# A change to a kernel

A Trainium2 kernel in raw Bass. Each change is traced through the code before it is run; then its result is given, and at the end why.

## The inputs

From the reference program:

~~~python
D_MODEL = 1024
BATCH = 1
SEQ = 512
DEPTH = 2
N_EVEN = (DEPTH + 1) // 2
N_ODD = DEPTH // 2
A_HEADS = 8
HEAD_DIM = 64
A_WIDTH = A_HEADS * HEAD_DIM
ATTN_BLOCK = 128
B_WIDTH = D_MODEL // 2
B_BLOCKS = 8
B_BLOCK_DIM = B_WIDTH // B_BLOCKS
CONV_WIDTH = 4
RG_C = 8.0
IN_AB = 3 * A_WIDTH + A_HEADS + 2 * B_WIDTH
C_WIDTH = 2 * D_MODEL
C_GROUPS = 8
C_GROUP_DIM = C_WIDTH // C_GROUPS
C_CHUNK = 128
MEM_LEN = 256
X_HEADS = 4
X_HEAD_DIM = D_MODEL // X_HEADS
N_GROUPS = 4
EXPERTS_PER_GROUP = 8
N_EXPERTS = N_GROUPS * EXPERTS_PER_GROUP
TOP_K = 2
D_EXPERT = D_MODEL // 2
EPS = 1e-6
kernel_name = "hybrid_fox_rglru_gmlp_hmoe"
~~~

The reference program's inputs, by name, type and shape:

~~~text
x: float32 [1, 512, 1024]
mem: float32 [1, 256, 1024]
norm_mix: float32 [2, 1024]
norm_cross: float32 [2, 1024]
norm_mem: float32 [2, 1024]
norm_ffn: float32 [2, 1024]
ab_w_in: float32 [1, 1024, 2568]
ab_f_bias: float32 [1, 8]
ab_q_gain: float32 [1, 64]
ab_k_gain: float32 [1, 64]
ab_conv_w: float32 [1, 4, 512]
ab_conv_b: float32 [1, 512]
ab_wa: float32 [1, 8, 64, 64]
ab_ba: float32 [1, 512]
ab_wx: float32 [1, 8, 64, 64]
ab_bx: float32 [1, 512]
ab_lambda: float32 [1, 512]
ab_w_out: float32 [1, 1024, 1024]
c_w_in: float32 [1, 1024, 4096]
c_b_in: float32 [1, 4096]
c_v_gain: float32 [1, 2048]
c_w_s: float32 [1, 8, 128, 128]
c_b_s: float32 [1, 8, 128]
c_w_out: float32 [1, 2048, 1024]
x_wq: float32 [2, 1024, 1024]
x_wkv: float32 [2, 1024, 2048]
x_wo: float32 [2, 1024, 1024]
x_q_gain: float32 [2, 256]
x_k_gain: float32 [2, 256]
moe_wg: float32 [2, 1024, 4]
moe_bg: float32 [2, 4]
moe_we: float32 [2, 1024, 32]
moe_be: float32 [2, 32]
moe_w_gate: float32 [2, 32, 1024, 512]
moe_w_up: float32 [2, 32, 1024, 512]
moe_w_down: float32 [2, 32, 512, 1024]
~~~

## The kernel

This version passes the check below. Parts that the changes do not touch are left out, as marked.

~~~python
from contextlib import ExitStack
import concourse.bass as bass
from concourse import mybir
F32 = mybir.dt.float32
F32R = mybir.dt.float32r
U32 = mybir.dt.uint32
I32 = mybir.dt.int32
ACT = mybir.ActivationFunctionType
ALU = mybir.AluOpType
AX = mybir.AxisListType
P = 128
D = 1024
KD = D // P
T = 512
TM = T // P
MEM = 256
MM = MEM // P
# ... lines 18 to 23 left out
X_HEADS, X_DIM = 4, 256
# ... lines 25 to 59 left out
def dense_plan():
    plan, unit = {}, 0
    for layer in range(LAYERS):
        dense = ([("in", 10), ("out", 4)] if layer % 2 == 0 else [("cin", 16), ("cout", 8)])
        for name, units in dense + [("kv", 6), ("xq", 4), ("kv3", 2), ("xo", 4)]:
# ... lines 65 to 98 left out
def first_step(name, layer, c):
    return STEP0["kv3", layer] if (name, c) == ("kv", 3) else STEP0[name, layer] + steps_of(name) * c
def round_plan():
    names, half = [], {}
    for l in range(LAYERS):
        names += [("nmix", l, m) for m in range(TM)]
        if l % 2 == 0:
# ... lines 106 to 112 left out
            names += [("out", l, 1)] + [("nmem", l, m) for m in range(MM)]
            half.update({("out", l, 1): 0, ("nmem", l, 0): 1, ("nmem", l, 1): 1})
        else:
            names += [("cin", l, 0), ("rrow", l, 0)] + [("cin", l, c) for c in range(1, 8)]
            names += [("mix", l, 0), ("cout", l, 0), ("cout", l, 1)] + [("nmem", l, m) for m in range(MM)]
# ... lines 118 to 120 left out
        names += [("kv", l, 0), ("ncross", l, 0), ("kv", l, 1), ("ncross", l, 1), ("kv", l, 2), ("ncross", l, 2), ("ncross", l, 3)]
        names += [("xq", l, 0), ("xkT", l, 0), ("xkT", l, 1), ("xq", l, 1)]
        names += [("kv", l, 3)]
        half.update({("nmix", l, m): l for m in range(TM)})
        half.update({("ncross", l, m): 0 if m == 1 else 1 for m in range(TM)})
        half.update({("kv", l, 0): 1, ("kv", l, 1): 0, ("kv", l, 2): 1, ("xkT", l, 0): 1, ("xkT", l, 1): 1})
        names += [("xo", l, c) for c in range(2)]
        half.update({("xq", l, 0): 0, ("xq", l, 1): 1, ("kv", l, 3): 0, ("xo", l, 0): 0, ("xo", l, 1): 1})
# ... lines 129 to 137 left out
    return {name: i for i, name in enumerate(names)}, half, nth
# ... lines 139 to 141 left out
DENSE = ("in", "out", "cin", "cout", "kv", "xq", "xo")
# ... lines 143 to 148 left out
GAIN_OF = {"in": "mix", "cin": "mix", "kv": "mem", "kv3": "mem", "xq": "cross"}
PACK = {}
PACKED = 0
for _name, _parts, _shape in (("fbias", A_HEADS, (1,)), ("qg", A_DIM, (1,)), ("kg", A_DIM, (1,)),
                              ("convw", P, (4, CONV)), ("convb", P, (4,)), ("bab", P, (4,)), ("bxb", P, (4,)),
                              ("lam", P, (4,)), ("xqg", P, (LAYERS, 2)), ("xkg", P, (LAYERS, 2)),
# ... lines 155 to 161 left out
def program(nc, A, out):
    ctx = ExitStack()
    with ctx:
# ... lines 165 to 171 left out
        def sb(name, shape, dt=F32, over=None, skip=0):
            if over is None:
                off = at[0]
                at[0] += -(-width(shape) // 32) * 32
            else:
                off = spot[over][0] + skip
                assert skip + width(shape) <= spot[over][1], (name, over)
            spot[name] = (off, width(shape))
            return nc.alloc_sbuf_tensor_at(name, shape, dt, offset=off)
        def sem(name):
            return ctx.enter_context(nc.semaphore(name))
        x = sb("x", [P, TM, D])
        ring = sb("ring", [P, RING, UNIT])
        split_buf = sb("split_buf", [P, 2 * STAGE * 512])
        wh = sb("wh", [P, STAGE, 512], F32R, over="split_buf")
        wl = sb("wl", [P, STAGE, 512], F32R, over="split_buf", skip=STAGE * 2048)
        slot6 = sb("slot6", [P, UNIT], over="split_buf")
# ... lines 189 to 197 stand in the diff
        ones = sb("ones", [P, P], F32R)
        causal = sb("causal", [P, P], F32R)
        identr = sb("identr", [P, P], F32R)
        ckey = sb("ckey", [P, TM * A_HEADS])
        iota = sb("iota", [P, SLOTS])
        ids = sb("ids", [P, EXPERTS])
        fold = sb("fold", [2 * ROUTES, ROUTES])
        halfp = sb("halfp", [P, 32])
        columns_of = sb("columns_of", [P, 8])
        onecol, slot_no = columns_of[:, 0:1], columns_of[:, 1:3]
        wcol = columns_of[:, 4:6]
        ss = sb("ss", [P, 32])
# ... lines 210 to 222 left out
        extra = sb("extra", [P, 16384])
        small = sb("small", [P, PACKED])
        assert at[0] <= nc.sbuf_usable_end, (at[0], nc.sbuf_usable_end)
        junk = sb("junk", [P, D], over="work")
        prob = sb("prob", [P, 4, MEM], over="work")
# ... lines 228 to 237 left out
        xqg, xkg, gcol, ub, vg, rbias = sm("xqg"), sm("xkg"), sm("gcol"), sm("ub"), sm("vg"), sm("rbias")
# ... lines 239 to 248 left out
        E = 1024
# ... lines 250 to 259 left out
        pt2 = sb("pt2", [P, PT_COLS], over="nat")
        pt3 = sb("pt3", [P, PT_COLS], over="extra", skip=56 * E)
        negcr = sb("negcr", [P, T], F32R, over="nat", skip=5 * E)
# ... lines 263 to 265 left out
        qn = sb("qn", [P, TM, A_W], over="nat")
        xcT = sb("xcT", [P, 4, T], over="gain")
        iT = sb("iT", [P, 4, T], over="extra", skip=16 * E)
        aT = sb("aT", [P, 4, T], over="gain")
# ... lines 270 to 274 left out
        assert at[0] <= nc.sbuf_usable_end, (at[0], nc.sbuf_usable_end)
        v1 = sb("v1", [P, TM, C_W], over="extra", skip=0)
        uT = sb("uT", [P, 16, T], over="extra", skip=32 * E)
        gh = sb("gh", [P, 16, T], F32R, over="acts")
        gl = sb("gl", [P, 16, T], F32R, over="extra", skip=32 * E)
        vbias = sb("vbias", [P, 2048], over="nat")
        wsT = sb("wsT", [P, C_GROUPS, P], over="wblk")
        wsn = sb("wsn", [P, C_GROUPS, P], over="extra", skip=28 * 1024)
        bs = sb("bs", [P, C_GROUPS, P], over="work", skip=4096)
        gt = sb("gt", [P, 2, T], over="work")
        vjunk = sb("vjunk", [P, T], over="extra", skip=36 * E)
        mem = sb("mem", [P, MM, D], over="nat")
        mem_junk = sb("mem_junk", [P, D], over="wblk")
# ... lines 288 to 296 stand in the diff
        gmax = sb("gmax", [P, TM], over="extra", skip=21 * E)
        gbest = sb("gbest", [P, TM, 4], over="extra", skip=21 * E + 128)
        gcode = sb("gcode", [P, TM, 4], over="extra", skip=21 * E + 256)
        gtop = sb("gtop", [P, TM], over="extra", skip=21 * E + 384)
        ge = sb("ge", [P, TM, 4], over="extra", skip=21 * E + 448)
        gee = sb("gee", [P, TM, 4], over="extra", skip=21 * E + 512)
        gw = sb("gw", [P, TM, 1], over="extra", skip=21 * E + 576)
        goff = sb("goff", [P, TM, 4], over="extra", skip=21 * E + 640)
        em8 = sb("em8", [P, TM, 8], over="extra", skip=21 * E + 832)
        ei8 = sb("ei8", [P, TM, 8], U32, over="extra", skip=22 * E)
        w01 = sb("w01", [P, TM, 2], over="extra", skip=22 * E + 128)
        ed = sb("ed", [P, TM, 1], over="extra", skip=22 * E + 192)
        ex = sb("ex", [P, TM, 1], over="extra", skip=22 * E + 256)
# ... lines 310 to 321 left out
        yh = sb("yh", [P, D], F32R, over="acts", skip=0)
        yl = sb("yl", [P, D], F32R, over="acts", skip=4 * E)
# ... lines 324 to 336 left out
        tabw = sb("tabw", [P, EXPERTS, TM, 4], F32R, over="nat")
# ... lines 338 to 342 left out
        xnl = sb("xnl", [P, TM, D], F32R, over="extra", skip=32 * E)
        xnh = sb("xnh", [P, TM, D], F32R, over="extra", skip=48 * E)
        ps = ctx.enter_context(nc.psum_tensor("ps", [P, 8, 512], F32))
# ... lines 346 to 350 left out
        consts_ready = sem("consts_ready")
        params = sem("params_loaded")
        x_loaded = [sem(f"x_loaded{m}") for m in range(TM)]
        squares = sem("squares")
        norm_rstd = sem("norm_rstd")
        var_ready, rstd_ready = sem("var_ready"), sem("rstd_ready")
        hi_ready = sem("hi_ready")
        sq_ready, sq_used = sem("sq_ready"), sem("sq_used")
        heads_ready = sem("heads_ready")
        res_added = sem("res_added")
        out_stored = sem("out_stored")
        S = {n: sem(n) for n in (
# ... lines 363 to 369 stand in the diff
            "h_ready hT_done hT_ready yh_ready y_split mixed y_added half_down half_mixed half_out"
        ).split()}
        over_full = [sem(f"over_full{l}") for l in range(LAYERS)]
        over_step = [sem(f"over_step{l}") for l in range(LAYERS)]
        chain, achain, pchain = sem("dve_chain"), sem("act_chain"), sem("pool_chain")
        settled = sem("settled")
        block = ctx.enter_context(nc.Block())
        x_in = A["x"].rearrange("b (m p) d -> p (b m) d", p=P)
        x_out = out.rearrange("b (m p) d -> p (b m) d", p=P)
        mem_in = A["mem"].rearrange("b (m p) d -> p (b m) d", p=P)
        IN_COL = [0, A_W, 3 * A_W + A_HEADS, 2 * A_W, 3 * A_W + A_HEADS + B_W]
        def kcols(w, c0, n):
            return w[:, c0:c0 + n].rearrange("(k p) n -> p k n", p=P)
        def dense_unit(name, l, u):
            if name == "cout":
                c, part = divmod(u, 4)
                return kcols(A["c_w_out"][0], 512 * c, 512)[:, 4 * part:4 * part + 4], 512
            c = u // 2
            w, col = {"in": (A["ab_w_in"][0], IN_COL[c % 5]),
                      "out": (A["ab_w_out"][0], 512 * c),
                      "cin": (A["c_w_in"][0], 512 * ((c + 4) % 8)),
                      "kv": (A["x_wkv"][l], 512 * c),
# ... lines 392 to 398 left out
        def expert_unit(l, q, j):
            stage, p = divmod(j, 2)
# ... lines 401 to 412 left out
            return mine.rearrange("p (k n) -> p k n", n=cols)
        def thin_view(part):
            return thin_w[:, 0:KD * 2 * ROUTES].rearrange("p (k n) -> p k n", n=2 * ROUTES)[:, :, part * ROUTES:(part + 1) * ROUTES]
        def by_row(v):
            return v.rearrange("p (c k) -> p k c", k=KD)
        def half_by_row(v, c):
            return by_row(v)[:, :, 64 * c:64 * (c + 1)]
        def half_row(v, c):
            return v.rearrange("p (k c) -> p k c", k=KD)[:, :, 64 * c:64 * (c + 1)]
        def after(eng, s, n):
            if not isinstance(n, int) or n > 0:
                eng.wait_ge(s, n)
# ... lines 425 to 430 stand in the diff
            return 4 * HALF[name] + (TURN_BANK[name[:2]][name[2]] if name[:2] in TURN_BANK else 0)
        def round_done(eng, name):
            if name[0] in DENSE:
                eng.wait_ge(w_used, first_step(*name) + steps_of(name[0]))
            else:
                eng.wait_ge(acc_done, PLAIN[name] + 1)
            return first_bank(name)
        def took(name):
            return taken[HALF[name]]
        def wait_taken(eng, name):
            eng.wait_ge(taken[HALF[name]], NTH[name] + 1)
        def all_taken(eng, next_name):
# ... lines 443 to 447 left out
        def gain_of_step(t):
            for (name, l), t0 in STEP0.items():
                if t0 <= t < t0 + STEPS * PLAN[name, l][1]:
                    if name not in GAIN_OF:
                        return None
                    at_ = (KINDS.index(GAIN_OF[name]) * LAYERS + l) * KD + (t - t0) % KD
# ... lines 454 to 467 left out
        def split_lo(dve, pos, upto):
            for t in range(pos, upto):
# ... lines 470 to 472 left out
                if g is None:
                    dve.tensor_tensor(wl[:, t % STAGE, :], ring[:, SLOT[unit], 512 * s:512 * (s + 1)],
                                      wh[:, t % STAGE, :].bitcast(F32), ALU.subtract).then_inc(wl_ready, 1)
                else:
                    dve.scalar_tensor_tensor(out=wl[:, t % STAGE, :], in0=ring[:, SLOT[unit], 512 * s:512 * (s + 1)], scalar=g,
                                             in1=wh[:, t % STAGE, :].bitcast(F32), op0=ALU.mult, op1=ALU.subtract)\
                       .then_inc(wl_ready, 1)
            return max(pos, upto)
        def unit_of_step(t):
            for key, t0 in STEP0.items():
                if t0 <= t < t0 + STEPS * PLAN[key][1]:
                    return PLAN[key][0] + (t - t0) // STEPS, (t - t0) % STEPS
            raise AssertionError(t)
        N_STEPS = _steps
        items_x = [(h, i) for h in range(X_HEADS) for i in range(TM)]
        N_ITEMS = len(items_x)
        SCORES, SCORE_BANK, PT_BANK, Q_BANK, O_BANK = 3, (2, 0, 1), (4, 7), (2, 3, 2, 3, 3, 3, 3, 3), 5
# ... lines 490 to 498 left out
        @block.sync
        def _(sp):
            def free_slot(unit, l):
                user = USED_BY[unit]
                if user is not None:
                    dense, moe = units_before(user + 1)
                    if dense > units_before(user)[0]:
                        sp.wait_ge(wl_ready, STEPS * dense)
                    else:
                        sp.wait_ge(stage_used, (moe + 1) // 2)
                elif SLOT[unit] == RING:
                    sp.wait_ge(w_used, STEPS * units_before(unit)[0])
# ... lines 511 to 518 stand in the diff
                    sp.wait_ge(S["o_done"], X_HEADS * (l + 1))
                elif SLOT[unit] in (RING + 5, ONCE):
                    sp.wait_ge(acc_done, PLAIN["route", l, 0] + 1)
            def load_dense(name, l, u):
                free_slot(u, l)
                src, cols = dense_unit(name, l, u - PLAN[name, l][0])
                sp.dma_start(slot(u, cols), src).then_inc(ring_full[SLOT[u]], 16)
            sp.dma_start(x[:, 0, :], x_in[:, 0, :]).then_inc(x_loaded[0], 16)
            load_dense("in", 0, 0)
            for m in range(1, TM):
                sp.dma_start(x[:, m, :], x_in[:, m, :]).then_inc(x_loaded[m], 16)
            for (name, l), (u0, n) in PLAN.items():
                if name != "moe":
# ... lines 532 to 534 left out
                for q in range(PAIRS):
                    for j in range(2 * STAGES):
# ... lines 537 to 539 left out
                        sp.dma_start(slot(u, cols), src).then_inc(ring_full[SLOT[u]], 16)
                if l + 1 < LAYERS:
                    load_dense("cin", l + 1, PLAN["cin", l + 1][0])
                sp.wait_ge(S["tab_ready"], l + 1)
                n = sp.value_load(mosti[0:1, 0:1], min_val=0, max_val=T)
                with sp.If(n > CAP):
                    with sp.Fori(1, PASSES) as c:
                        with sp.If(n > c * CAP):
                            sp.wait_ge(stage_used, STAGES * PAIRS * (l + 1))
                            with sp.Fori(0, PAIRS) as e:
                                for part, k in enumerate((0, 10, 12)):
                                    sp.wait_ge(over_step[l], c * (OVER * PAIRS) + e * OVER + (1 - OVER * PAIRS + k))
                                    for j in range(4):
                                        src, cols = expert_unit(l, e, 4 * part + j)
                                        sp.dma_start(slot(u0 + OVER_AT[j], cols), src).then_inc(over_full[l], 16)
                            sp.wait_ge(over_step[l], c * (OVER * PAIRS) + 1)
                            settle(sp)
                        sp.nop()
                sp.nop()
            for m in range(TM):
                sp.wait_ge(S["half_out"], TM * (LAYERS - 1) + m + 1)
                sp.dma_start(x_out[:, m, 0:512], x[:, m, 0:512]).then_inc(out_stored, 16)
            sp.wait_ge(out_stored, 2 * 16 * TM)
        @block.tensor
        def _(pe):
# ... lines 565 to 568 left out
            def dense(name, l, c, hi, lo, flip=False, rows=TM, ready=None, between={}, k0=0, lead=None):
                b = begin((name, l, c))
                steps = steps_of(name)
                t0 = first_step(name, l, c)
                def step(k, tiles):
                    for m in tiles:
                        for i, (w, a) in enumerate(((wh, hi), (wl, hi), (wh, lo))):
                            flags = dict(start=(k == 0 and i == 0), stop=(k == steps - 1 and i == 2))
                            if flip:
                                mm = pe.matmul(ps[:, b + m, 0:T], w[:, (t0 + k) % STAGE, m * P:(m + 1) * P],
                                               a[:, k, :], **flags)
                            else:
                                mm = pe.matmul(ps[:, b + m, :], a[:, (k + k0) % steps, m * P:(m + 1) * P],
                                               w[:, (t0 + k) % STAGE, :], **flags)
                    return mm
                if lead:
                    for m in range(rows):
                        for k in range(STAGE):
                            lead(m, k)
                            pe.wait_ge(wl_ready, t0 + k + 1)
# ... lines 589 to 591 left out
                for k in range(STAGE if lead else 0, steps):
                    if k in between:
                        between[k]()
                    pe.wait_ge(wl_ready, t0 + k + 1)
# ... lines 596 to 639 left out
            def thin_f(l):
                b = begin(("f", l, 0))
                pe.wait_ge(S["small_lo"], 1)
                for k in range(KD):
                    for i, (part, a) in enumerate(((0, ah), (1, ah), (0, al))):
# ... lines 645 to 712 left out
            def fox(l):
# ... lines 714 to 729 left out
                def tops(r):
                    def run():
                        b = begin(("top", l, r))
                        if r == 0:
                            wait_taken(pe, ("kT", l, 0))
                            pe.wait_ge(S["c_rows"], 1)
                        g, tiles = TOPS[r]
                        for t, i in enumerate(tiles):
# ... lines 738 to 741 left out
                        for t, i in enumerate(tiles):
# ... lines 743 to 756 left out
                def scores(u):
                    g, j = FOX_UNITS[u]
                    n = T - j * P
                    if u >= 2:
                        pe.wait_ge(S["fe_done"], 2 * (u - 1))
# ... lines 762 to 768 left out
                    mm.then_inc(S["fs_done"], 1)
                def values(u):
                    g, j = FOX_UNITS[u]
                    pe.wait_ge(S["fe_done"], 2 * (u + 1))
                    if j == 0 and g >= 2:
                        pe.wait_ge(S["fo_copied"], g - 1)
# ... lines 775 to 780 left out
                    if j == TM - 1:
                        mm.then_inc(S["fo_done"], 1)
# ... lines 783 to 807 left out
                dense("out", l, 0, ah, al, k0=4,
                      ready=lambda k: pe.wait_ge(S["rec_lo"], k + 1) if k < 4 else pe.wait_ge(S["fo_lo"], k - 3))
                pe.wait_ge(S["fo_copied"], A_PAIRS)
                dense("out", l, 1, ah, al, k0=4, between={5: lambda: norm_T("nmem", l, range(MM))})
            def gmlp(l):
# ... lines 813 to 843 left out
                dense("cout", l, 1, gh, gl, between={6: lambda: norm_T("nmem", l, range(MM))})
            def cross(l):
                nc = lambda m: lambda: norm_T("ncross", l, [m])
                dense("kv", l, 0, mh, ml, rows=MM)
                dense("kv", l, 1, mh, ml, rows=MM, between={2: nc(0)})
                dense("kv", l, 2, mh, ml, rows=MM, between={2: nc(1), 6: nc(2)})
                n0 = (2 if l == 0 else 6)
                def k_turn(r):
                    def run():
                        pe.wait_ge(heads_ready, n0 + 2)
                        b = begin(("xkT", l, r))
                        for j in range(4):
                            for m in range(MM):
                                mm = pe.transpose(ps[:, b + j, m * P:(m + 1) * P],
                                                  xkn[:, m, (4 * r + j) * P:(4 * r + j + 1) * P], ident[:, :])
                        mm.then_inc(acc_done, 1)
                    return run
                dense("xq", l, 0, ah, al, lead=tile_ready("ncross", l, {(1, 0): 3}), between={4: k_turn(0), 6: k_turn(1)})
                dense("xq", l, 1, ah, al)
                t0, h0, q0 = N_ITEMS * l, X_HEADS * l, KD * l
# ... lines 864 to 882 stand in the diff
                    if n >= 2:
                        pe.wait_ge(S["pt_copied"], t0 + n - 1)
                    for j in range(MM):
                        mm = pe.transpose(ps[:, PT_BANK[n % 2], j * P:(j + 1) * P], prob[:, n % 4, j * P:(j + 1) * P],
                                          ident[:, :])
                    mm.then_inc(S["pt_done"], 1)
                def values(h):
                    pe.wait_ge(S["pt_copied"], t0 + TM * (h + 1))
                    if h:
                        pe.wait_ge(S["o_copied"], 2 * (h0 + h))
                    for half in range(2):
                        for j in range(MM):
                            mm = pe.matmul(ps[:, O_BANK + half, :],
                                           xv[:, j, h * X_DIM + half * P:h * X_DIM + (half + 1) * P], ptX[h % 2][:, j, :],
                                           start=(j == 0), stop=(j == MM - 1))
                    mm.then_inc(S["o_done"], 1)
# ... lines 899 to 903 left out
                dense("kv", l, 3, mh, ml, rows=MM, between={1: turns(0, 1), 5: turns(2, 3)})
                scores(0)
                half_taken(pe, ("xo", l, 0), 0)
                for n in range(1, SCORES):
                    scores(n)
                half_taken(pe, ("xo", l, 0), 1)
                for n in range(N_ITEMS):
                    if n + SCORES < N_ITEMS:
                        scores(n + SCORES)
                    if n + 1 < N_ITEMS:
# ... lines 914 to 918 left out
                def heads_out(h):
                    return lambda: pe.wait_ge(S["o_copied"], 2 * (h0 + h + 1))
                def first():
                    pe.wait_ge(S["p_done"], t0 + N_ITEMS)
                    heads_out(0)()
                def last_values():
                    values(X_HEADS - 1)
                    heads_out(1)()
                dense("xo", l, 0, ah, al, between={0: first, 1: lambda: transposes(N_ITEMS - 1), 2: last_values, 4: heads_out(2),
                                                   6: heads_out(3)})
                dense("xo", l, 1, ah, al, between={5: lambda: first_turns(l)})
            def gather(b, bank, block):
                n = filled(b)
                for kk in range(2):
                    k = 2 * block + kk
                    for m in range(TM):
                        for i, a in enumerate((xnh, xnl)):
                            mm = pe.matmul(by_expert(ps[:, bank, kk * 256:(kk + 1) * 256], n), a[:, m, k * P:(k + 1) * P],
# ... lines 937 to 948 left out
            def mix_half(q, m, bank, half):
                for i, a in enumerate((yh, yl)):
# ... lines 951 to 983 left out
            def experts(l):
# ... lines 985 to 1003 left out
                def first_gathers():
                    pe.wait_ge(S["xn_hi"], 2 * TM * (l + 1))
                    def add_half(a, low, m, block):
                        bank = FIRST_BANKS[block]
                        for kk in range(2):
                            k = 2 * block + kk
                            mm = pe.matmul(ps[:, bank, kk * 256:(kk + 1) * 256], a[:, m, k * P:(k + 1) * P],
                                           oh[:, 0, m, :], start=(m == 0 and not low and kk == 0),
                                           stop=(m == TM - 1 and low and kk == 1))
# ... lines 1013 to 1067 left out
                def last_mix(q):
                    pe.wait_ge(S["selT_ready"], q0 + q + 1)
                    pe.wait_ge(S["y_added"], 4 * (q0 + q))
                    for half in range(2):
                        pe.wait_ge(S["y_split"], 2 * (q0 + q) + half + 1)
                        for m in range(TM):
                            for i, a in enumerate((yh, yl)):
# ... lines 1075 to 1117 left out
                with pe.If(n > CAP):
                    pe.wait_ge(S["y_added"], TM * PAIRS * (l + 1))
                    with pe.Fori(1, PASSES) as c:
                        with pe.If(n > c * CAP):
                            with pe.Fori(0, PAIRS) as e:
# ... lines 1123 to 1126 left out
                                for k in range(KD):
                                    for m in range(TM):
                                        for i, a in enumerate((xnh, xnl)):
# ... lines 1130 to 1174 left out
        def _(act):
            pos = [0]
            links = [0]
            def link(ins):
                links[0] += 1
                ins.then_inc(achain, 1)
                act.wait_ge(achain, links[0])
            def split(key, c, between=None):
                first = first_step(*key, c)
                for s in sorted(between or {}):
                    pos[0] = split_hi(act, pos[0], first + s)
                    between[s]()
                pos[0] = split_hi(act, pos[0], first + steps_of(key[0]))
# ... lines 1188 to 1190 left out
            def tile_square(kind, src, m, throwaway):
# ... lines 1192 to 1194 left out
                act.activation(throwaway[:, :], src[:, m, :], ACT.Square, scale=float(D) ** -0.5,
# ... lines 1196 to 1212 left out
            def mem_squares(l):
                act.wait_ge(S["mem_loaded"], 16 * (l + 1))
                for m in range(MM):
# ... lines 1216 to 1224 left out
            def copy_out(name, dst, tiles, kind):
                b = round_done(act, name)
                act.wait_ge(norm_rstd, nats_upto(kind, name[1]))
                for m in tiles:
                    kw = dict(scale=rnorm[:, KINDS.index(kind), m:m + 1])
                    ins = act.activation(dst(m), ps[:, b + m, :], ACT.Copy, **kw)
                    if m == tiles[-1] and m == (MM if name[0] == "kv" else TM) - 1:
                        ins.then_inc(took(name), 1)
            def fox(l, square):
# ... lines 1234 to 1254 left out
                def q_out():
# ... lines 1256 to 1259 left out
                    act.wait_ge(S["rows_clear"], 1)
                    act.activation(negcr[0:A_HEADS, :], negc[:, :], ACT.Copy).then_inc(S["c_rows"], 1)
# ... lines 1262 to 1270 left out
                split(("in", l), 3, {0: q_round, 1: q_out, 3: k_copy})
# ... lines 1272 to 1275 left out
                act.wait_ge(S["rows_clear"], 2)
# ... lines 1277 to 1281 left out
                for g, (dst, bias) in enumerate(((xbT, bab), (iT, bxb))):
# ... lines 1283 to 1298 left out
                def exps(u):
                    g, j = FOX_UNITS[u]
                    act.wait_ge(S["fs_done"], u + 1)
                    if j == 0 and g >= 2:
                        act.wait_ge(S["fo_done"], g - 1)
                    for e in range(2):
                        h = j * A_HEADS + 2 * g + e
                        act.activation(fox_pt(g, e, j), ps[:, fox_scores(u) + e, 0:T - j * P], ACT.Exp,
                                       bias=ckey[:, h:h + 1]).then_inc(S["fe_done"], 1)
                def output_hi(g):
                    act.wait_ge(S["fo_copied"], g + 1)
                    act.activation(ah[:, g, :], ov[:, g % 2, :], ACT.Copy).then_inc(S["fo_hi"], 1)
                def rec_his():
                    act.wait_ge(S["fo_done"], A_PAIRS - 1)
# ... lines 1313 to 1325 left out
                for m in range(MM):
                    tile_hi(("nmem", l, m), mh, m, KD)
            def gmlp(l, square):
# ... lines 1329 to 1361 left out
                split(("cout", l), 1, {10 + m: (lambda m=m: tile_hi(("nmem", l, m), mh, m, KD)) for m in range(MM)})
            def cross(l):
                split(("kv", l), 0, {3 + 2 * m: (lambda m=m: x_square(2 * l, m)) for m in range(TM - 1)})
                nc_hi = lambda m: lambda: tile_hi(("ncross", l, m), ah, m, KD)
                split(("kv", l), 1, {1: lambda: x_square(2 * l, TM - 1), 4: lambda: head_squares(("kv", l, 0), MM, X_DIM), 7: nc_hi(0)})
                split(("kv", l), 2, {4: lambda: head_squares(("kv", l, 1), MM, X_DIM), 7: nc_hi(1)})
                split_next()
                copy_out(("kv", l, 2), lambda m: xv[:, m, 0:512], range(MM), "mem")
# ... lines 1370 to 1373 left out
                t0, h0, q0 = N_ITEMS * l, X_HEADS * l, KD * l
                def turned(j):
                    act.wait_ge(S["q_turned"], q0 + j + 1)
                    act.activation(xqT[:, j, :], ps[:, Q_BANK[j], :], ACT.Copy, scale=xqg[:, l, j % 2:j % 2 + 1])\
                       .then_inc(S["q_out"], 1)
# ... lines 1379 to 1384 left out
                split(("kv", l), 3, {3: squares(0, 1), 4: squares(2, 3), 5: turns(0, 1), 7: turns(2, 3)})
                split_next(STAGE - 1)
                copy_out(("kv", l, 3), lambda m: xv[:, m, 512:1024], range(MM), "mem")
                split_next(1)
                def exps(n):
                    act.wait_ge(S["mx_done"], t0 + n + 1)
                    if n >= 4:
                        act.wait_ge(S["pt_done"], t0 + n - 3)
                    act.activation(prob[:, n % 4, :], ps[:, SCORE_BANK[n % SCORES], 0:MEM], ACT.Exp, bias=nmax[:, n:n + 1],
                                   accum_out=rsum[:, n:n + 1]).then_inc(S["p_done"], 1)
                def copies(n):
                    h, i = items_x[n]
                    act.wait_ge(S["pt_done"], t0 + n + 1)
                    if h >= 2:
                        act.wait_ge(S["o_done"], h0 + h - 1)
                    act.activation(ptX[h % 2][:, :, i * P:(i + 1) * P],
                                   ps[:, PT_BANK[n % 2], 0:MEM].rearrange("p (j n) -> p j n", n=P),
                                   ACT.Copy).then_inc(S["pt_copied"], 1)
                def output_hi(h, part):
                    act.wait_ge(S["o_done"], h0 + h + 1)
                    act.activation(ah[:, 2 * h + part, :], ps[:, O_BANK + part, :], ACT.Copy).then_inc(S["o_hi"], 1)
                def last_hi():
                    for part in range(2):
                        output_hi(X_HEADS - 1, part)
                for n in range(2):
                    exps(n)
                for n in range(N_ITEMS):
                    if n + 2 < N_ITEMS:
# ... lines 1413 to 1421 left out
                def square(c, m):
                    after(act, S["half_squares"], n + TM * c + m)
                    act.activation(half_junk[:, :], x[:, m, 512 * c:512 * (c + 1)], ACT.Square, scale=float(D) ** -0.5,
# ... lines 1425 to 1459 left out
            def experts(l):
# ... lines 1461 to 1463 left out
                if l + 1 < LAYERS:
                    act.wait_ge(S["ws_turned"], 1)
                    for j, bank in enumerate(WS_BANKS):
# ... lines 1467 to 1472 left out
                def gathered(b, block, bank):
                    act.wait_ge(S["x_gathered"], 4 * (b0 + b) + block + 1)
                    for kk in range(2):
                        k = 2 * block + kk
                        n = filled(b)
                        ins = act.activation(by_expert(xg[:, b % 2, k, :], n), by_expert(ps[:, bank, kk * 256:(kk + 1) * 256], n),
# ... lines 1479 to 1534 left out
            for i, kind in enumerate(KINDS):
# ... lines 1536 to 1554 left out
        def _(dve):
            pos = [0]
            links = [0]
            def link(ins):
                links[0] += 1
                ins.then_inc(chain, 1)
                dve.wait_ge(chain, links[0])
            def split(key, c, between=None):
                first = first_step(*key, c)
                for s in sorted(between or {}):
                    pos[0] = split_lo(dve, pos[0], first + s)
                    between[s]()
                pos[0] = split_lo(dve, pos[0], first + steps_of(key[0]))
# ... lines 1568 to 1580 left out
            def tile_lo(name, hi, lo, m, kts):
# ... lines 1582 to 1585 left out
                dve.tensor_tensor(lo[:, 0:kts, m * P:(m + 1) * P], src,
                                  hi[:, 0:kts, m * P:(m + 1) * P].bitcast(F32), ALU.subtract).then_inc(took(name), 1)
# ... lines 1588 to 1623 left out
            def fox(l):
# ... lines 1625 to 1628 left out
                dve.tensor_tensor(thin_view(1)[:, :, 0:A_HEADS], wsmall[:, :, 0:A_HEADS],
                                  thin_view(0)[:, :, 0:A_HEADS].bitcast(F32), ALU.subtract).then_inc(S["small_lo"], 1)
# ... lines 1631 to 1636 left out
                link(dve.tensor_scalar(xqg[:, :, :], xqg[:, :, :], float(X_DIM) ** -0.5, None, ALU.mult))
# ... lines 1638 to 1651 left out
                def f_sums():
                    dve.wait_ge(S["f_ln"], 2)
                    link(dve.tensor_tensor(zf[:, :], zf[:, :], ef[:, :], ALU.subtract))
                    dve.tensor_tensor_scan(negc[:, :], onecol[0:A_HEADS, :].to_broadcast([A_HEADS, T]), zf[:, :], 0.0,
                                           ALU.mult, ALU.subtract).then_inc(S["negc_ready"], 1)
                    link(dve.tensor_tensor(spl[:, :], lam2[:, :], spl[:, :], ALU.subtract))
# ... lines 1658 to 1670 left out
                def maxima(r):
                    g, tiles = TOPS[r]
                    b = round_done(dve, ("top", l, r))
                    for t, i in enumerate(tiles):
# ... lines 1675 to 1740 left out
                def output(g):
                    dve.wait_ge(S["fo_done"], g + 1)
                    after(dve, S["fo_copied"], g)
                    dve.reciprocal(osum[:, :], ps[:, fox_out(g) + 1, :]).then_inc(S["fo_ready"], 1)
                    dve.wait_ge(S["fo_ready"], g + 1)
                    after(dve, S["fo_hi"], g - 1)
                    after(dve, S["fo_lo"], g - 1)
                    dve.tensor_tensor(ov[:, g % 2, :], ps[:, fox_out(g), :], osum[:, :], ALU.mult).then_inc(S["fo_copied"], 1)
                def output_lo(g):
                    dve.wait_ge(S["fo_copied"], g + 1)
                    dve.wait_ge(S["fo_hi"], g + 1)
                    dve.tensor_tensor(al[:, g, :], ov[:, g % 2, :], ah[:, g, :].bitcast(F32),
                                      ALU.subtract).then_inc(S["fo_lo"], 1)
# ... lines 1754 to 1765 left out
                for m in range(4):
                    dve.wait_ge(S["rec_hi"], m + 1)
                    dve.tensor_tensor(al[:, 4 + m, :], gbT[:, m, :], ah[:, 4 + m, :].bitcast(F32),
                                      ALU.subtract).then_inc(S["rec_lo"], 1)
# ... lines 1770 to 1774 left out
                for m in range(MM):
                    tile_lo(("nmem", l, m), mh, ml, m, KD)
            def gmlp(l):
# ... lines 1778 to 1830 left out
                def gated(*kts):
                    def run():
                        for kt in kts:
                            r, j = divmod(kt, 2)
# ... lines 1835 to 1851 left out
                between = {10 + m: (lambda m=m: tile_lo(("nmem", l, m), mh, ml, m, KD)) for m in range(MM)}
                between[3] = lambda: residual(("cout", l, 0), 512, False)
                split(("cout", l), 1, between)
            def cross(l):
                last = ("out", l, 1, 512) if l % 2 == 0 else ("cout", l, 1, 512)
                args = (MM, 2, X_DIM)
                xkh = lambda c: lambda: head_scales(("kv", l, c), *args, lambda m: xkn[:, m, 512 * c:512 * (c + 1)])
                split(("kv", l), 0, {3 + m: (lambda m=m: residual(last[:3], last[3], True, (m,))) for m in range(TM)})
                nc_lo = lambda m: lambda: tile_lo(("ncross", l, m), ah, al, m, KD)
                split(("kv", l), 1, {4: lambda: head_means(("kv", l, 0), *args), 6: xkh(0), 8: nc_lo(0)})
                split(("kv", l), 2, {4: lambda: head_means(("kv", l, 1), *args), 6: xkh(1), 8: nc_lo(1)})
                split_next()
                wait_taken(dve, ("kv", l, 2))
                for m in range(2, TM):
                    nc_lo(m)()
                def k_out(r):
                    def run():
                        b = round_done(dve, ("xkT", l, r))
# ... lines 1870 to 1875 stand in the diff
                xqh = lambda c: lambda: head_scales(("xq", l, c), *args, lambda m: xqn[:, m, 512 * c:512 * (c + 1)])
# ... lines 1877 to 1885 stand in the diff
                       .then_inc(S["mx_done"], 1)
                def normalise(n):
                    dve.wait_ge(S["p_done"], t0 + n + 1)
                    link(dve.reciprocal(rinv[:, n:n + 1], rsum[:, n:n + 1]))
                    dve.tensor_scalar(prob[:, n % 4, :], prob[:, n % 4, :], rinv[:, n:n + 1], None,
                                      ALU.mult).then_inc(S["pn_done"], 1)
                def output_lo(h, part):
                    dve.wait_ge(S["o_hi"], 2 * (h0 + h) + part + 1)
                    dve.tensor_tensor(al[:, 2 * h + part, :], ps[:, O_BANK + part, :],
                                      ah[:, 2 * h + part, :].bitcast(F32), ALU.subtract).then_inc(S["o_copied"], 1)
                def last_lo():
                    for part in range(2):
                        output_lo(X_HEADS - 1, part)
                for n in range(SCORES):
                    maxima(n)
                for n in range(N_ITEMS):
# ... lines 1902 to 1907 stand in the diff
                def small_scale():
                    dve.wait_ge(S[f"small_loaded{l + 1}"], 32)
                    dve.tensor_tensor(wsmall[:, :, :], wsmall[:, :, :],
                                      gcol[:, l, :].unsqueeze(2).to_broadcast([P, KD, ROUTES]), ALU.mult)\
                       .then_inc(S["small_scaled"], 1)
                def half_added():
                    b = round_done(dve, ("xo", l, 0))
                    for m in range(TM):
                        dve.tensor_tensor(x[:, m, 0:512], ps[:, b + m, :], x[:, m, 0:512], ALU.add).then_inc(S["x_half"], 1)
                    dve.engine_nop().then_inc(took(("xo", l, 0)), 1)
                def low(c, m):
                    dve.wait_ge(S["xt_hi"], 2 * TM * l + TM * c + m + 1)
                    bank = m if c == 0 else m % 3
                    dve.tensor_tensor(al[:, 4 * c:4 * c + 4, m * P:(m + 1) * P],
                                      ps[:, bank, :].rearrange("p (k n) -> p k n", n=P),
                                      ah[:, 4 * c:4 * c + 4, m * P:(m + 1) * P].bitcast(F32), ALU.subtract)\
# ... lines 1924 to 1943 left out
            def small_lo(l):
                dve.wait_ge(S["small_hi"], l + 2)
                dve.tensor_tensor(thin_view(1), wsmall[:, :, :], thin_view(0).bitcast(F32), ALU.subtract)\
                   .then_inc(S["small_lo"], 1)
            def route(l):
# ... lines 1949 to 1964 left out
                link(dve.scalar_tensor_tensor(out=gcode[:, :, :], in0=gbest[:, :, :], scalar=float(2 * GROUPS),
                                              in1=ids[:, 0:GROUPS].unsqueeze(1).to_broadcast(four),
                                              op0=ALU.mult, op1=ALU.subtract))
                link(dve.tensor_reduce(gtop[:, :], gcode[:, :, :], AX.X, ALU.max))
                link(dve.tensor_tensor(goff[:, :, :], gtop[:, :].unsqueeze(2).to_broadcast(four), gcode[:, :, :], ALU.subtract))
# ... lines 1970 to 1984 left out
                dve.tensor_tensor(ge[:, :, :], lg[:, :, 0:GROUPS], gmax[:, :].unsqueeze(2).to_broadcast(four),
                                  ALU.subtract).then_inc(S["g_sub"], 1)
                dve.tensor_tensor(ed[:, :, :], em8[:, :, 1:2], em8[:, :, 0:1], ALU.subtract).then_inc(S["e_sub"], 1)
# ... lines 1988 to 2007 left out
            def split_table():
# ... lines 2009 to 2012 left out
                dve.tensor_tensor(tabw[:, :, :, 1], tab[:, :, :, 1], tabw[:, :, :, 0].bitcast(F32), ALU.subtract)
                dve.tensor_tensor(tabw[:, :, :, 3], each, tabw[:, :, :, 2].bitcast(F32), ALU.subtract)
# ... lines 2015 to 2022 left out
            def rows_out(l):
                for i, rows in enumerate((rank_rows, weight_rows, scale_rows)):
# ... lines 2025 to 2045 left out
            def results_lo():
                return dve.tensor_tensor(yl[:, :], ps[:, Y:Y + 2, :].rearrange("p a n -> p (a n)"), yh[:, :].bitcast(F32),
                                         ALU.subtract)
            def result_lo(half):
                part = slice(512 * half, 512 * (half + 1))
                return dve.tensor_tensor(yl[:, part], ps[:, Y + half, :], yh[:, part].bitcast(F32), ALU.subtract)
# ... lines 2052 to 2054 left out
            def xn_lo(l, c, m):
                dve.wait_ge(S["xn_hi"], 2 * TM * l + TM * c + m + 1)
                dve.tensor_tensor(half_row(xnl[:, m, :], c), half_by_row(x[:, m, :], c), half_row(xnh[:, m, :], c).bitcast(F32),
                                  ALU.subtract).then_inc(S["xn_lo"], 1)
# ... lines 2059 to 2179 left out
        def _(pool):
            links = [0]
            def link(ins):
                links[0] += 1
                ins.then_inc(pchain, 1)
                pool.wait_ge(pchain, links[0])
# ... lines 2186 to 2192 left out
            def xn_low(l, c, m):
                pool.wait_ge(S["xn_hi"], 2 * TM * l + TM * c + m + 1)
                pool.tensor_tensor(half_row(xnl[:, m, :], c), half_by_row(x[:, m, :], c), half_row(xnh[:, m, :], c).bitcast(F32),
                                   ALU.subtract).then_inc(S["xn_low"], 1)
# ... lines 2197 to 2240 left out
            for l in range(LAYERS):
# ... lines 2242 to 2244 left out
                if l % 2 == 0:
# ... lines 2246 to 2250 left out
                    pool.memset(negcr[:, :].bitcast(F32), 0.0).then_inc(S["rows_clear"], 1)
                    round_done(pool, ("kT", l, 0))
                    pool.memset(negm[:, :].bitcast(F32), 0.0).then_inc(S["rows_clear"], 1)
                    pool.wait_ge(S["rec_ready"], 4)
                    pool.wait_ge(S["fo_done"], A_PAIRS)
# ... lines 2256 to 2263 left out
                norm_power("mem", MM)
                if l % 2:
                    for kt in range(16):
                        pool.wait_ge(S["gt_hi"], kt + 1)
                        pool.tensor_tensor(gl[:, kt, :], gt[:, kt % 2, :], gh[:, kt, :].bitcast(F32),
                                           ALU.subtract).then_inc(S["gt_lo"], 1)
                norm_power("cross", TM)
                power(2 * MM, "mem", MM)
                power(2 * MM, "mem", MM)
                power(2 * TM, "cross", TM)
                power(2 * TM, "cross", TM)
                pool.wait_ge(S["o_copied"], 2 * X_HEADS * (l + 1))
# ... lines 2276 to 2294 left out
def layout(inputs):
# ... lines 2296 to 2311 left out
    for name, key in (("xqg", "x_q_gain"), ("xkg", "x_k_gain"), ("gcol", "norm_ffn")):
# ... lines 2313 to 2316 left out
    for j, key in enumerate(("ab_wa", "ab_wx")):
# ... lines 2318 to 2322 left out
def kernel(**inputs):
# ... lines 2324 to 2328 left out
    out = nc.dram_tensor("out_x", (1, T, D), F32, kind="ExternalOutput").ap()
# ... lines 2330 to 2332 left out
~~~

## The check

Each version is built for the chip and then run in the instruction-level simulator with its race detector on. The run must end, and the outputs must be finite and agree with the reference within bounds. A version can fail by a data race, a semaphore race, a deadlock, NaN or inf, wrong values, a read of memory that it has not written, or a refusal by the build. The simulator fills memory that was never written with NaN and refuses most reads of bytes that still belong to an earlier tile.

## Change 1, to the kernel above

~~~diff
--- before.py
+++ after.py
@@ -189,9 +189,10 @@
         acts = sb("acts", [P, 8192])
         ah = sb("ah", [P, KD, T], F32R, over="acts")
         al = sb("al", [P, KD, T], F32R, over="acts", skip=16384)
-        nat = sb("nat", [P, 2, D])
+        pages = sb("pages", [P, 4, D])
+        nat = sb("nat", [P, 2, D], over="pages")
         slot7 = sb("slot7", [P, UNIT], over="nat")
-        gain = sb("gain", [P, 2, D])
+        gain = sb("gain", [P, 2, D], over="pages", skip=8192)
         slot8 = sb("slot8", [P, UNIT], over="gain")
         ident = sb("ident", [P, P])
         before = sb("before", [P, P], F32R)
@@ -288,9 +289,11 @@
         mh = sb("mh", [P, KD, MEM], F32R, over="extra", skip=0)
         ml = sb("ml", [P, KD, MEM], F32R, over="extra", skip=8 * E)
         xkn = sb("xkn", [P, MM, D], over="extra", skip=24 * E)
-        xkT = sb("xkT", [P, KD, MEM], over="extra", skip=32 * E)
+        xkT = sb("xkT", [P, KD, MEM], F32R, over="extra", skip=32 * E)
+        xkl = sb("xkl", [P, MM, D], F32R, over="extra", skip=24 * E)
         xv = sb("xv", [P, MM, D], over="extra", skip=40 * E)
-        xqT = sb("xqT", [P, KD, T], over="extra", skip=48 * E)
+        xqT = sb("xqT", [P, KD, T], F32R, over="extra", skip=48 * E)
+        xql = sb("xql", [P, KD, T], F32R, over="pages")
         xqn = sb("xqn", [P, TM, D], over="extra", skip=16 * E)
         ptX = [sb(f"ptX{h}", [P, MM, T], over="extra", skip=4 * h * E) for h in range(2)]
         lg = sb("lg", [P, TM, 36], over="extra", skip=20 * E)
@@ -363,7 +366,7 @@
             "small_loaded0 small_loaded1 small_loaded2 small_hi small_lo "
             "f_z f_e f_ln negc_ready v_ready xb_ready sp_e sp_ln xc_ready rg_sig rg_l rg_exp rg_var "
             "rg_sqrt rec_ready rec_hi rec_lo gate_ready "
-            "rows_clear c_rows fs_done fe_done fo_done fo_copied fo_ready fo_hi fo_lo q_turned q_out s_done mx_done p_done pn_done pt_done pt_copied o_done o_hi o_copied "
+            "rows_clear c_rows fs_done fe_done fo_done fo_copied fo_ready fo_hi fo_lo q_turned q_out q_low s_done mx_done p_done pn_done pt_done pt_copied o_done o_hi o_copied "
             "gains_loaded gains_loaded2 gains_turned gains_ready f_scaled k_rounded k_copied gb_scaled u_scaled u_out blocks_loaded mem_loaded spatial_done v_pre v_out vbias_loaded bs_loaded v_scaled ws_loaded ws_masked ws_turned wsT_ready gt_ready gt_hi gt_lo "
             "g_sub g_exp e_sub e_exp cnt_ready tab_ready "
             "small_scaled x_half xt_turned xt_hi xt_lo half_squares x_rstd xn_hi xn_lo xn_low lg_copied oh_tile oh_ready x_gathered xg_ready rows_src rows_turned rows_ready selT_ready wcol_ready silu_done logit_tile "
@@ -425,6 +428,9 @@
         def nats_upto(kind, l):
             done = NORMS[:NORMS.index((kind, l)) + 1]
             return sum(MM if k == "mem" else TM for k, _ in done)
+        def key_low(j):
+            r, i = divmod(j, 4)
+            return xkl[:, i // 2, 512 * r + MEM * (i % 2):512 * r + MEM * (i % 2 + 1)]
         def settle(eng):
             eng.sem_inc(settled, 1)
         def first_bank(name):
@@ -511,8 +517,10 @@
                 elif SLOT[unit] == RING + 1:
                     sp.wait_ge(acc_done, PLAIN["nmem", l, MM - 1] + 1)
                     sp.wait_ge(squares, nats_upto("mem", l))
+                    sp.wait_ge(S["s_done"], N_ITEMS * (l + 1))
                 elif SLOT[unit] == RING + 2:
                     sp.wait_ge(S["rec_ready"], 4)
+                    sp.wait_ge(S["s_done"], N_ITEMS * (l + 1))
                 elif SLOT[unit] == RING + 3:
                     sp.wait_ge(S["pt_done"], N_ITEMS * (l + 1))
                 elif SLOT[unit] == RING + 4:
@@ -864,19 +872,21 @@
                 def turn(j):
                     pe.wait_ge(heads_ready, n0 + 3 + j // 4)
                     if j >= 2:
-                        pe.wait_ge(S["q_out"], q0 + (j - 1 if j < 4 else j))
+                        pe.wait_ge(S["q_low"], q0 + (j - 1 if j < 4 else j))
                     for m in range(TM):
                         mm = pe.transpose(ps[:, Q_BANK[j], m * P:(m + 1) * P], xqn[:, m, j * P:(j + 1) * P], ident[:, :])
                     mm.then_inc(S["q_turned"], 1)
                 def scores(n):
                     h, i = items_x[n]
                     if i == 0:
-                        pe.wait_ge(S["q_out"], q0 + max(2 * h + 2, 4))
+                        pe.wait_ge(S["q_low"], q0 + max(2 * h + 2, 4))
                     if n >= SCORES:
                         pe.wait_ge(S["p_done"], t0 + n - SCORES + 1)
                     for kk in range(2):
-                        mm = pe.matmul(ps[:, SCORE_BANK[n % SCORES], 0:MEM], xqT[:, 2 * h + kk, i * P:(i + 1) * P],
-                                       xkT[:, 2 * h + kk, :], start=(kk == 0), stop=(kk == 1))
+                        j = 2 * h + kk
+                        for t, (q_, k_) in enumerate(((xqT, xkT[:, j, :]), (xqT, key_low(j)), (xql, xkT[:, j, :]))):
+                            mm = pe.matmul(ps[:, SCORE_BANK[n % SCORES], 0:MEM], q_[:, j, i * P:(i + 1) * P], k_,
+                                           start=(j % 2 == 0 and t == 0), stop=(j % 2 == 1 and t == 2))
                     mm.then_inc(S["s_done"], 1)
                 def transposes(n):
                     pe.wait_ge(S["pn_done"], t0 + n + 1)
@@ -1870,6 +1880,11 @@
                         for j in range(4):
                             ins = dve.tensor_scalar(xkT[:, 4 * r + j, :], ps[:, b + j, 0:MEM], xkg[:, l, j % 2:j % 2 + 1],
                                                     None, ALU.mult)
+                        link(ins)
+                        for j in range(4):
+                            ins = dve.scalar_tensor_tensor(out=key_low(4 * r + j), in0=ps[:, b + j, 0:MEM],
+                                                           scalar=xkg[:, l, j % 2:j % 2 + 1],
+                                                           in1=xkT[:, 4 * r + j, :].bitcast(F32), op0=ALU.mult, op1=ALU.subtract)
                         ins.then_inc(took(("xkT", l, r)), 1)
                     return run
                 args = (TM, 2, X_DIM)
@@ -1877,9 +1892,21 @@
                 split(("xq", l), 0, {6: k_out(0), 8: k_out(1)})
                 split(("xq", l), 1, {3: lambda: head_means(("xq", l, 0), *args), 5: xqh(0)})
                 means = lambda *ms: lambda: head_means(("xq", l, 1), ms, 2, X_DIM)
-                split(("kv", l), 3, {3: means(0, 1), 4: means(2, 3), 7: xqh(1)})
+                t0, h0, q0 = N_ITEMS * l, X_HEADS * l, KD * l
+                def query_low(j):
+                    dve.wait_ge(S["q_out"], q0 + j + 1)
+                    dve.scalar_tensor_tensor(out=xql[:, j, :], in0=ps[:, Q_BANK[j], :], scalar=xqg[:, l, j % 2:j % 2 + 1],
+                                             in1=xqT[:, j, :].bitcast(F32), op0=ALU.mult, op1=ALU.subtract)\
+                       .then_inc(S["q_low"], 1)
+                def first_lows():
+                    query_low(0)
+                    query_low(1)
+                def next_lows():
+                    query_low(2)
+                    query_low(3)
+                    xqh(1)()
+                split(("kv", l), 3, {3: means(0, 1), 4: means(2, 3), 6: first_lows, 7: next_lows})
                 split_next()
-                t0, h0 = N_ITEMS * l, X_HEADS * l
                 def maxima(n):
                     dve.wait_ge(S["s_done"], t0 + n + 1)
                     dve.tensor_reduce(nmax[:, n:n + 1], ps[:, SCORE_BANK[n % SCORES], 0:MEM], AX.X, ALU.max, negate=True)\
@@ -1902,6 +1929,8 @@
                     normalise(n)
                     if n + SCORES < N_ITEMS:
                         maxima(n + SCORES)
+                    if n % 2 and n < 8:
+                        query_low(4 + n // 2)
                     if n % TM >= 2 and n > TM:
                         output_lo(n // TM - 1, n % TM - 2)
                 split(("xo", l), 0, {4: last_lo})
~~~

### Trace

1. The diff in order.
   - `pages` [P,4,D] (16384 B); `nat` at its byte 0, `gain` at byte 8192.
   - `xkT`, `xqT` become F32R. New `xkl` [P,MM,D] F32R over `extra` at 24E, new `xql` [P,KD,T] F32R over all of `pages`.
   - New semaphore `q_low`; new helper `key_low(j)` slicing `xkl`.
   - Sync: `s_done` waits added for slots RING+1 and RING+2.
   - PE: `turn` and `scores` wait on `q_low` in place of `q_out`; scores issue six matmuls per item.
   - DVE `k_out`: a link, then four `key_low` writes. `query_low(j)` added in kv 3 at steps 6 and 7 and at n = 1, 3, 5, 7 of the item loop.

2. Space. `nat` and `gain` were 8192 B each, and `pages` is 16384 B, so `at[0]` does not grow. `nat` is 0..8191 and `gain` is 8192..16383 of `pages`, so older overlays on both keep their sizes. `xql` is 8*512*4 = 16384 B and passes the `sb` assert exactly. `xkl` is 2*1024*4 = 8192 B inside `extra` (65536 B).

3. Operands. `query_low` reads one PSUM input (`ps[:, Q_BANK[j], :]`) and one SBUF input (`xqT`), with an SBUF [P,1] scalar. The Trainium skill's PSUM page allows VectorE at most one tensor input from PSUM, which holds here and in `k_out`. Outputs are 4-byte in SBUF. The matmul operands are all F32R, written by ACT or DVE under F32R names. Each score is 256 fp32 columns, within one bank. Start is at j even, t = 0 and stop at j odd, t = 2; j = 2h+kk, so j's parity is kk, giving one start and one stop per item.

4. Semaphore counts of `q_low`. One increment per j, eight per layer, q0 = 8l. `turn(2)` waits q0+1 and reuses bank 2, which j = 0 used; `turn(3)` waits q0+2 for bank 3; `turn(4)` waits q0+4, since j = 3 used bank 3; `turn(7)` waits q0+7. Each wait covers the last DVE read of the bank. `query_low(j)` waits q_out q0+j+1, so the ACT read of that bank ends before DVE reads it. Bank collisions are closed there.

5. Does the DVE order deadlock? In kv 3, PE turns 0,1 at k = 1; ACT evacuates at step 5; DVE lows 0,1 at step 6; PE turns 2,3 at k = 5, needing q_low q0+1 and q0+2. DVE needs the splits below step 6 and the two `means` calls to get there, and splitting runs ahead of the multiply. Lows 2,3 at step 7 follow ACT's turns at 7. Then n = 1 gives low 4, n = 3 low 5, n = 5 low 6, n = 7 low 7. `scores(8)` is issued at PE n = 5 and needs q_low q0+6, already given after DVE n = 3; `scores(12)` at n = 9 needs q0+8, given after n = 7. No cycle appears in printed lines; the PE and ACT calls for j = 4..7 stand in left-out lines.

6. Slot waits. Slot 7 lies on `nat`, slot 8 on `gain`, both now under `xql`. Their loads wait `s_done` for N_ITEMS*(l+1), after every read of `xql` in that layer. Which units use these slots is left out; a kv3 unit there would block scores, but no printed line shows one. `mem` (over `nat`) is last read by the nmem transposes and squares, before the kv rounds; `xql` is first written after xq, so that reuse is ordered.

7. Does `key_low` damage the source of `k_turn(1)`? For r = 0, j = 0..3 gives i//2 in 0,1 and columns 0..255 or 256..511. So it writes columns 0:512 of both rows of `xkl`, the same bytes as `xkn` columns 0:512. `k_turn(1)` reads `xkn` columns (4+j)*128, that is 512 to 1023. Disjoint; and `k_turn(0)`'s reads end before `round_done` passes. For r = 1, columns 512:1024 are written after `k_turn(1)`'s `acc_done`. This sharing is sound.

8. What else lives at 24E to 32E of `extra`? The line `xqn = sb("xqn", [P, TM, D], over="extra", skip=16 * E)` has width 4*1024*4 = 16384 = 16E, so it spans 16E to 32E. Row m = 2 starts at 16E + 2*4096 = 24E and row m = 3 at 28E. Hence `xkl[:, 0, :]` is `xqn[:, 2, :]` byte for byte, and `xkl[:, 1, :]` is `xqn[:, 3, :]`. Is `xqn` written between the `key_low` writes and their reads?

9. DVE program order: `split(("xq", l), 0, {6: k_out(0), 8: k_out(1)})` writes all of `xkl`. Next, `split(("xq", l), 1, {... 5: xqh(0)})` writes `xqn[:, m, 0:512]` with `args = (TM, 2, X_DIM)`, so m = 0..3. Rows 2 and 3, columns 0:512, replace `key_low(0)` to `key_low(3)`. Then `next_lows` ends in `xqh(1)()`, which writes columns 512:1024 and replaces `key_low(4)` to `key_low(7)`. Nothing rewrites `xkl` afterwards in that layer.

10. The reads: `scores(n)` runs after kv 3's multiply and takes `key_low(j)` for every j. `scores(0)` waits q_low q0+4, reached just before `xqh(1)` but long after `xqh(0)`. For j = 0, `key_low(0)` holds `xqn[:, 2, 0:256]`, the normalised queries of tokens 256..383. `turn` needs those query bytes as queries, so the transposes remain right while the key corrections are lost.

11. Size of the error. The true low part is a rounding residue, far below one. The replacement is a normalised query value of order one, finite. The product `xqT` times it adds a term comparable to the real score, in every head and both layers. Softmax weights become unrelated to the reference.

12. Is it a race instead? Both writers are on DVE; PE's xq 1 round waits for `took(("xkT", l, r))` of the `key_low` writes, and the splits before `xqh(0)` wait for steps of that round; PE reads `xqn` only after `heads_ready`. `xqh(0)` precedes lows that `scores(0)` waits for. For heads 2 and 3, `scores(8)` waits q_low q0+6, given after `xqh(1)`. The overwrite is therefore ordered, not left to chance.

13. Weighing. Space, operand rules, bank reuse and the printed semaphore counts hold. The certain fault on every schedule is that `xqn` rows 2 and 3 overwrite `xkl` before the scores read it. The left-out slot assignment is only a possible hang. The forecast is finite but wrong outputs.

Verdict before the run: it gives wrong values (chance of passing: 4 in 100).

### Result

The version read memory that it had not written, or went out of bounds.

~~~text
RuntimeError: Attempt to read data for sbuf tensor xkl_142 (id: 99) accessed memory that's potentially conflicting with
  - xqn_146 (line 180, 
~~~

## Trying a fix

Steps 8 to 10 found it. The message's `xkl_142` is the low keys at 24E; `xqn_146` is the 16E to 32E tile whose rows 2 and 3 replaced them. The message is cut after "line 180". The repair needs disjoint bytes for `xkl` until the last score.

~~~diff
--- before.py
+++ after.py
@@ -291,8 +291,8 @@
         xkn = sb("xkn", [P, MM, D], over="extra", skip=24 * E)
         xkT = sb("xkT", [P, KD, MEM], F32R, over="extra", skip=32 * E)
-        xkl = sb("xkl", [P, MM, D], F32R, over="extra", skip=24 * E)
+        xkl = sb("xkl", [P, MM, D], F32R, over="nat")
         xv = sb("xv", [P, MM, D], over="extra", skip=40 * E)
         xqT = sb("xqT", [P, KD, T], F32R, over="extra", skip=48 * E)
-        xql = sb("xql", [P, KD, T], F32R, over="pages")
+        xql = sb("xql", [P, TM, D], F32R, over="extra", skip=16 * E)
         xqn = sb("xqn", [P, TM, D], over="extra", skip=16 * E)
         ptX = [sb(f"ptX{h}", [P, MM, T], over="extra", skip=4 * h * E) for h in range(2)]
@@ -885,6 +885,7 @@
                     for kk in range(2):
                         j = 2 * h + kk
-                        for t, (q_, k_) in enumerate(((xqT, xkT[:, j, :]), (xqT, key_low(j)), (xql, xkT[:, j, :]))):
-                            mm = pe.matmul(ps[:, SCORE_BANK[n % SCORES], 0:MEM], q_[:, j, i * P:(i + 1) * P], k_,
+                        q_hi, q_lo = xqT[:, j, i * P:(i + 1) * P], xql[:, i, j * P:(j + 1) * P]
+                        for t, (q_, k_) in enumerate(((q_hi, xkT[:, j, :]), (q_hi, key_low(j)), (q_lo, xkT[:, j, :]))):
+                            mm = pe.matmul(ps[:, SCORE_BANK[n % SCORES], 0:MEM], q_, k_,
                                            start=(j % 2 == 0 and t == 0), stop=(j % 2 == 1 and t == 2))
                     mm.then_inc(S["s_done"], 1)
@@ -1896,6 +1897,9 @@
                 def query_low(j):
                     dve.wait_ge(S["q_out"], q0 + j + 1)
-                    dve.scalar_tensor_tensor(out=xql[:, j, :], in0=ps[:, Q_BANK[j], :], scalar=xqg[:, l, j % 2:j % 2 + 1],
-                                             in1=xqT[:, j, :].bitcast(F32), op0=ALU.mult, op1=ALU.subtract)\
+                    dve.scalar_tensor_tensor(out=xql[:, :, j * P:(j + 1) * P],
+                                             in0=ps[:, Q_BANK[j], :].rearrange("p (m n) -> p m n", n=P),
+                                             scalar=xqg[:, l, j % 2:j % 2 + 1],
+                                             in1=xqT[:, j, :].rearrange("p (m n) -> p m n", n=P).bitcast(F32),
+                                             op0=ALU.mult, op1=ALU.subtract)\
                        .then_inc(S["q_low"], 1)
                 def first_lows():
~~~

`xkl` fills the 8192 bytes of `nat`, free after the `nmem` round until the `s_done` wait of slot RING+1. `xql` takes each `xqn` column block only after `turn(j)` read it, since `q_out` follows `q_turned`; no space is added. The risks are a left-out writer of 16E to 32E gated only on the turns, a left-out user of `nat`, and slot assignments that could hang. None shows in printed lines, so passing is more likely than not. Chance of passing: 70 in 100.

The patched version passed the check.

The run confirms that the patched version passes, though not on a chip. The patch cures the fault and keeps all three products. It lays `xql` in place over `xqn`, giving up the separate bytes that let `xqn` outlive `turn(j)`. `gain` is no longer used here, so the `s_done` wait for RING+2 is more order than needed and could go; no run tested that. That the left-out lines leave these bytes alone was a guess.

## Why change 1 failed

The rule is the check's own: most reads of bytes that another tile wrote last are refused, and the read of `xkl` here is one of them. Before the change `xkn` was the only other tile that the printed lines of `cross` read from the bytes of `xqn` rows 2 and 3, and `round_done` in `k_out` ended its transposes before `xqh(0)` wrote. A chip would be harmed: the code orders the overwrite before the read, so normalised query values would stand in for key residues in every head.

The trace in hindsight. Steps 8 to 10 found the overlap, the two `xqh` overwrites and the read that follows; their byte numbers recount correctly. Step 13 went wrong with "The forecast is finite but wrong outputs." It assumed that the run would reach the comparison of outputs. The check's statement that the simulator "refuses most reads of bytes that still belong to an earlier tile" was never applied, so the refusal that stops the run before any comparison was missed. Step 11's softmax claim was not run.

The hang that step 13 calls possible did not show in the patched version, which keeps the slot overlays on `nat` and `gain` and both added `s_done` waits.

To carry over. When a buffer is laid over bytes whose old contents are dead, list every other overlay of those bytes that may be written between the new buffer's first write and its last read. If the last writer used another name, expect this simulator to refuse most such reads rather than let wrong values through.
